# A change to a kernel

A Trainium2 kernel in raw Bass. Each change is traced through the code before it is run; then its result is given, and at the end why.

## The inputs

From the reference program:

~~~python
D_MODEL = 1024
BATCH = 1
SEQ = 256
DEPTH = 2
GRID_W = 64
CTX_LEN = 256
HEAD_DIM = 128
N_Q_HEADS = D_MODEL // HEAD_DIM
N_KV_HEADS = 2
GQA_GROUP = N_Q_HEADS // N_KV_HEADS
Q_BLOCK = 128
ROPE_THETA = 10000.0
ROPE_AXIS_DIM = HEAD_DIM // 2
ATTN_SCALE = HEAD_DIM ** -0.5
D_HYENA = D_MODEL
HYENA_ORDER = 2
HYENA_BANDS = 16
HYENA_EMB = 1 + 2 * HYENA_BANDS
HYENA_FILTER_HIDDEN = 64
SHORT_CONV = 3
DECAY_TARGET = 1e-2
FAST_DECAY_PCT = 0.3
SLOW_DECAY_PCT = 1.5
MIN_DECAY = math.log(DECAY_TARGET) / FAST_DECAY_PCT
MAX_DECAY = math.log(DECAY_TARGET) / SLOW_DECAY_PCT
D_FNET = D_MODEL
FNET_GROUPS = 4
FNET_GROUP_DIM = D_FNET // FNET_GROUPS
D_FF = 4 * D_MODEL
N_BRANCH = 3
N_MOD = 6
Q_W = N_Q_HEADS * HEAD_DIM
KV_W = N_KV_HEADS * HEAD_DIM
HY_W = (HYENA_ORDER + 1) * D_HYENA
OFF_Q = 0
OFF_K = OFF_Q + Q_W
OFF_V = OFF_K + KV_W
OFF_HY = OFF_V + KV_W
OFF_FN = OFF_HY + HY_W
OFF_G = OFF_FN + D_FNET
D_IN = OFF_G + N_BRANCH * D_MODEL
ALPHA = (2 * DEPTH) ** 0.25
~~~

The reference program's inputs, by name, type and shape:

~~~text
x: float32 [1, 256, 1024]
c: float32 [1, 1024]
ctx: float32 [1, 256, 1024]
c_ctx: float32 [1024]
w_ada: float32 [2, 1024, 6144]
b_ada: float32 [2, 6144]
w_in: float32 [2, 1024, 8704]
b_in: float32 [2, 8704]
conv_w: float32 [2, 3, 3072]
conv_b: float32 [2, 3072]
hy_w1: float32 [2, 33, 64]
hy_b1: float32 [2, 64]
hy_freq1: float32 [2, 64]
hy_w2: float32 [2, 64, 64]
hy_b2: float32 [2, 64]
hy_freq2: float32 [2, 64]
hy_w3: float32 [2, 64, 4096]
hy_skip: float32 [2, 2, 1024]
q_gain: float32 [2, 128]
k_gain: float32 [2, 128]
w_att_o: float32 [2, 1024, 1024]
w_hy_o: float32 [2, 1024, 1024]
w_fn_o: float32 [2, 1024, 1024]
w_out: float32 [2, 1024, 1024]
b_out: float32 [2, 1024]
ln1_g: float32 [2, 1024]
ln1_b: float32 [2, 1024]
w_mlp1: float32 [2, 1024, 4096]
b_mlp1: float32 [2, 4096]
w_mlp2: float32 [2, 4096, 1024]
b_mlp2: float32 [2, 1024]
ln2_g: float32 [2, 1024]
ln2_b: float32 [2, 1024]
~~~

## The kernel

This version passes the check below. Parts that the changes do not touch are left out, as marked.

~~~python
import math
from contextlib import ExitStack
import numpy as np
import concourse.bass as bass
from concourse import mybir
F32 = mybir.dt.float32
F32R = mybir.dt.float32r
ALU = mybir.AluOpType
ACT = mybir.ActivationFunctionType
AX = mybir.AxisListType
P = 128
D = 1024
NC = D // P
S = 256
T = 2 * S
DEPTH = 2
# ... lines 17 to 21 left out
OFF_K = D
OFF_V = OFF_K + NKV * HEAD
OFF_HY = OFF_V + NKV * HEAD
OFF_FN = OFF_HY + 3 * D
OFF_G = OFF_FN + D
D_IN = OFF_G + 3 * D
UC = 256
UW = NC * UC
NG = D // UC
BANDS = 16
EMB = 1 + 2 * BANDS
FH = 64
# ... lines 34 to 44 left out
VEC = {}
# ... lines 46 to 50 left out
    VEC[_name] = _at
    _at += _n
NVEC = _at
# ... lines 54 to 72 left out
def ada(l, js):
    out, js = [], list(js)
    for n, j in enumerate(js):
        out.append([("ada", l, j)] + ([("adaT", l, js[n - 1])] if n else []))
    if js:
        out.append([("adaT", l, js[-1])])
    return out
def filters(l, cg, o):
    return [[(k, l, cg, o)] for k in ("K0", "K1", "KN")]
def hyena(l, fills):
    streams = (0, 1) if l == 0 else (1,)
    fills = list(fills)
    def units(cg):
        return [("hy", l, cg, part) for part in (2, 0, 1)]
    first = units(0)
    out = [first[0]] + woven(halves(*first[1:]), [[]] + (filters(l, 0, 0) if l else [[]]))
    gates = {0: [], 1: [], 2: [], 3: [0, 1]} if l == 0 else {0: [0], 1: [1], 2: [], 3: [2, 3]}
    for cg in range(NG):
        pieces = halves(*(units(cg + 1) if cg + 1 < NG else []), *[("gate", l, 1, j) for j in gates[cg]])
        n = len(fills) // (NG - cg)
        mine, fills = fills[:n], fills[n:]
        both = []
        for m in range(max(len(pieces), len(mine))):
            both += pieces[m:m + 1] + mine[m:m + 1]
        for o in range(2):
            z = [[(k, l, cg, x, o) for k in "TFI"] for x in streams]
            nk = (l, cg, 1) if o == 0 else (l, cg + 1, 0)
            kk = filters(*nk) if nk[1] < NG and nk != (0, 0, 1) else [[], [], []]
            split = [[("hsplit", l, cg, x)] if o else [] for x in streams]
            if len(z) == 2:
                groups = [[z[0][0], z[1][0]], [z[0][1]], kk[0], [z[1][1]], [z[0][2]] + split[0], kk[1], [z[1][2]],
                          kk[2] + split[1]]
            else:
                groups = [[z[0][0]], [z[0][1]], kk[0], [z[0][2]] + split[0], kk[1], kk[2]]
            half = len(both) // 2
            out += woven(both[half * o:half * (o + 1) if o == 0 else None], groups)
    assert not fills
    return out
def fourier(l, fills):
    streams = (0, 1) if l == 0 else (1,)
    more = [("gate", l, 1, 2)] if l == 0 else []
    last = [("gate", l, 1, 3)] if l == 0 else []
# ... lines 115 to 119 left out
    for g in range(1, NG):
        groups = [[(k, l, g, x)] for k in ("S1", "S2") for x in streams]
        groups = [groups[0] + groups[1], groups[2] + groups[3]] if l == 0 else groups
        out += woven(pieces[g - 1], groups)
    return out
def attention(l, fills):
    out = [("k", l), ("proj", l, 2, 0), ("KR1", l), ("v", l), ("gate", l, 2, 2), ("KR2", l), ("proj", l, 2, 1),
           ("KR3", l), ("q", l, 0), ("gate", l, 2, 3), ("QR", l, 0), ("proj", l, 2, 2), ("proj", l, 2, 3)]
    items = ITEMS[l]
    per = len(items) // 4
    groups = [[] for _ in range(len(items) + 3)]
    for n, it in enumerate(items):
        groups[n].append(("SC",) + it)
        groups[n + 1].append(("SN",) + it)
        groups[n + 2].append(("TP",) + it)
        groups[n + 3].append(("PV",) + it)
    fills = list(fills)
    for j in range(4):
        if j < 3:
            mine = halves(("q", l, j + 1)) + [[("QR", l, j + 1)]]
        else:
            mine = halves(("gate", l, 0, 0), ("gate", l, 0, 1))
        n = len(fills) // (4 - j)
        mine, fills = mine + fills[:n], fills[n:]
        gr = groups[j * per:(j + 1) * per] if j < 3 else groups[j * per:]
        if j < 3 and l:
            out += mine[0] + gr[0] + mine[1] + gr[1] + mine[2]
            out += woven(mine[3:], gr[2:])
        else:
            out += woven(mine, gr)
    out.append(("xback", l))
# ... lines 151 to 175 stand in the diff
    for c in range(NC):
        if c + 1 < NC:
            out.append(("hb1", l, which, c + 1))
        out.append(("hb2", l, which, c))
    return out
def mlp(l):
# ... lines 182 to 186 left out
    def down(g):
        for j in range(4):
            out.append(("mlp2", l, g, j))
    up(0)
    up(1)
    down(0)
    up(2)
# ... lines 194 to 200 stand in the diff
    out += woven([x for p in zip(ada(0, range(8)) + [[]]) for x in p],
                 [[], [("f1", 0)], [("f1", 1)], [("f2", 0)], [("f2", 1)]] + filters(0, 0, 0) + filters(0, 0, 1))
# ... lines 203 to 222 stand in the diff
ITEM_NO = {it: n for its in ITEMS for n, it in enumerate(its)}
# ... lines 224 to 234 stand in the diff
UNIT_NO = {s: n for n, s in enumerate(UNITS)}
AUXES = [s for s in SCHEDULE if s[0] in AUX]
AUX_NO = {s: n for n, s in enumerate(AUXES)}
SPLITS = [s for s in UNITS if s[0] != "ada"]
SPLIT_NO = {s: n for n, s in enumerate(SPLITS)}
EC_NO = {s: n for n, s in enumerate([s for s in SCHEDULE if s[0] in ("K1", "F")])}
Z_NO = {s: n for k in "TFI" for n, s in enumerate([s for s in SCHEDULE if s[0] == k])}
# ... lines 242 to 253 left out
def build_program(nc, a, out_dram):
    es = ExitStack()
    with es:
        def sb(name, shape, dt=F32):
            return es.enter_context(nc.sbuf_tensor(name, shape, dt))
# ... lines 259 to 263 left out
        hh = sb("hh", [P, NC, T], F32R)
        hl = sb("hl", [P, NC, T], F32R)
# ... lines 266 to 269 left out
        st = sb("st", [P, 4, T])
        cons = sb("cons", [P, NCON])
        vecs = sb("vecs", [P, DEPTH, NVEC])
        mods = sb("mods", [P, DEPTH, 6 * NC, 2])
        scale1 = sb("scale1", [P, DEPTH, 2, NC, 2])
        gateb = sb("gateb", [P, DEPTH, 2, NC, 2])
# ... lines 276 to 281 stand in the diff
        hx = sb("hx", [P, 1536])
        ksc = sb("ksc", [P, 2, 2])
        small = sb("small", [P, 48])
        inner = ExitStack()
        s2 = inner.enter_context(nc.sbuf_tensor("s2", [P, 2 * NC * T], F32))
# ... lines 287 to 290 left out
        aux = es.enter_context(nc.psum_tensor("aux", [P, 2, 2, T], F32))
# ... lines 292 to 297 left out
        xback_in = sem("xback_in")
        x_kept = sem("x_kept")
        hi_made = sem("hi_made")
        lo_made = sem("lo_made")
        unit_summed = sem("unit_summed")
        aux_summed = sem("aux_summed")
        act_step_done = sem("act_step_done")
        dve_step_done = sem("dve_step_done")
# ... lines 306 to 312 stand in the diff
            return cons[0:parts, CON[name]:CON[name] + n]
        def vec(l, name, i=0, parts=P):
            return vecs[0:parts, l, VEC[name] + i:VEC[name] + i + 1]
        fwd = con("hy_fwd", 4 * P).rearrange("p (c a k) -> p c a k", c=2, a=2)
        inv = con("hy_inv", 4 * P).rearrange("p (c a k) -> p c a k", c=2, a=2)
        fcs = con("fnet", 4 * S).rearrange("p (k c n) -> p k c n", k=2, c=2)
# ... lines 319 to 321 left out
        ident = con("ident", P)
        ones = con("ones", P)
        XI = s2[:, 2048:2048 + NC * T].rearrange("p (c t) -> p c t", c=NC)
# ... lines 325 to 342 left out
        def gates(l, b, j):
            at = (1040 if b == 1 else 5120) + 1024 * (j % 2)
            if b == 1 and l:
                at = 1040 + 1024 * j - S
# ... lines 347 to 350 left out
        K = xs[:, 0:1024].rearrange("p (g t) -> p g t", g=2)
        V = xs[:, 1024:2048].rearrange("p (t n) -> p t n", t=4)
        PR = [xs[:, 2048:2560], xs[:, 2560:3072], s2[:, 7168:7680], s2[:, 7680:8192]]
        bv = hx[0:1, 1024:1024 + NKV * HEAD]
        PT = [xs[:, 3072 + 512 * b:3584 + 512 * b].rearrange("p (k q) -> p k q", k=4) for b in (0, 1)]
        QG = [s2[:, 1024 * b:1024 * (b + 1)].rearrange("p (i t) -> p i t", i=2) for b in (0, 1)]
        QSQ = s2[:, 2048:3072].rearrange("p (i t) -> p i t", i=2)
        RT = s2[:, 3072:4096].rearrange("p (k i t) -> p k i t", k=2, i=2)
        DG = s2[:, 4096:5120].rearrange("p (k t) -> p k t", k=8)
# ... lines 360 to 367 stand in the diff
            return (0, 1) if l == 0 else (1,)
        def toks(l):
            return range(4) if l == 0 else range(2, 4)
        def tok(s):
            return slice(s * S, s * S + S)
        def hidden(g):
            return (oh, ol) if g % 2 == 0 else (bh, bl)
        def acts(step):
            return ACT_ENDS[AT[step]]
        def dves(step):
            return DVE_ENDS[AT[step]]
# ... lines 379 to 386 left out
        def _(sp):
            for u in range(len(UNITS)):
                if u >= RAW:
                    if UNITS[u - RAW] in SPLIT_NO:
                        sp.wait_ge(hi_made, SPLIT_NO[UNITS[u - RAW]] + 1)
                        sp.wait_ge(lo_made, SPLIT_NO[UNITS[u - RAW]] + 1)
# ... lines 393 to 396 left out
        def _(pool):
            pool.dma_start(cvec[:], a["ct"]).then_inc(vec_in, 16)
            pool.dma_start(vecs[:], a["vecs"]).then_inc(vec_in, 16)
# ... lines 400 to 403 left out
            pool.dma_start(XI, a["xt"]).then_inc(x_in, 16)
            for n, s in enumerate(SCHEDULE):
                if s[0] == "f2" and s[1] == 1 or s[0] == "hprep" and s[1]:
                    l = 0 if s[0] == "f2" else s[1]
                    if l:
                        pool.wait_ge(dve_step_done, dves(("hb2", l, 0, NC - 1)))
                        pool.wait_ge(unit_summed, units(("mlp2", l - 1, 3, 3)))
                        pool.wait_ge(x_kept, 16)
# ... lines 412 to 419 left out
                    pool.wait_ge(aux_summed, auxes(("KN", l, NG - 1, 1)))
                    pool.wait_ge(dve_step_done, dves(("K0", l, NG - 1, 1)))
                    pool.dma_start(bv, a["bv"][:, l]).then_inc(bv_in, 16)
# ... lines 423 to 435 stand in the diff
            def wait_operands(s, k):
                kind, l = s[0], s[1]
                x = 1
                if kind == "proj" and s[2] == 1:
                    pe.wait_ge(dve_step_done, dves(("hsplit", l, k // 2, x)))
                elif kind == "proj" and s[2] == 2:
                    pe.wait_ge(dve_step_done, dves(("S2", l, k // 2, x)))
                elif kind == "proj":
                    pe.wait_ge(dve_step_done, dves(("PV", l, k, x, 1)))
                elif kind == "out":
                    pe.wait_ge(dve_step_done, dves(("msplit", l, k // 2)))
                elif kind == "mlp1":
                    pe.wait_ge(dve_step_done, dves(("hb2", l, 1, k)))
                elif kind == "mlp2":
                    pe.wait_ge(dve_step_done, dves(("msq", l, s[2], k // 2)))
                else:
                    pe.wait_ge(dve_step_done, dves(("hb2", l, 0, k)))
            def open_unit(s):
                u = UNIT_NO[s]
                if s in SPLIT_NO:
                    pe.wait_ge(lo_made, SPLIT_NO[s] + 1)
# ... lines 457 to 487 left out
            def chunk(s, i):
# ... lines 489 to 494 left out
                mh, ml, cs = hh, hl, cols(l)
# ... lines 496 to 499 left out
                elif kind == "k":
                    cs = slice(0, T)
# ... lines 502 to 519 left out
            def aux_step(s):
                kind, l = s[0], s[1]
                n = AUX_NO[s]
                A = bank(s)
# ... lines 524 to 529 left out
                if kind == "adaT":
                    pe.wait_ge(act_step_done, acts(("ada",) + s[1:]))
# ... lines 532 to 541 left out
                elif kind == "K0":
                    _, _, cg, o = s
                    pe.wait_ge(act_step_done, acts(("f2", l)))
                    pe.wait_ge(w3_in[o], 16 * (NG * l + cg + 1))
# ... lines 546 to 561 left out
                elif kind == "T":
# ... lines 563 to 568 left out
                    for par in range(2):
                        for i in range(2):
                            src = z[:, i, tok(st_)].rearrange("p (t a) -> p a t", a=2)[:, par]
# ... lines 572 to 593 left out
                elif kind == "S2":
                    _, _, g, st_ = s
                    pe.wait_ge(act_step_done, acts(("S1", l, g, st_)))
# ... lines 597 to 616 left out
                elif kind == "KR2":
                    pe.wait_ge(dve_step_done, dves(("KR1", l)))
# ... lines 619 to 625 left out
                elif kind == "SC":
                    _, _, h, st_, qc = s
                    pe.wait_ge(dve_step_done, dves(("QR", l, h // 2)))
                    pe.wait_ge(dve_step_done, dves(("KR3", l)))
                    at = st_ * S + qc * P
# ... lines 631 to 633 left out
                elif kind == "TP":
                    _, _, h, st_, qc = s
                    pe.wait_ge(dve_step_done, dves(("SN",) + s[1:]))
                    for kc in range(4 if st_ else 2):
                        last = nc.tensor.transpose(A[:, 0, kc * P:kc * P + P], PR[ITEM_NO[s[1:]] % 4][:, kc * P:kc * P + P], ident)
                elif kind == "PV":
                    _, _, h, st_, qc = s
                    pe.wait_ge(act_step_done, acts(("TP",) + s[1:]))
                    pe.wait_ge(act_step_done, acts(("v", l)))
                    n = 4 if st_ else 2
# ... lines 644 to 667 stand in the diff
                    chunk(s[1], 0)
                elif s[0] == "ada":
                    ada_unit(s)
                elif s[0] == "v":
# ... lines 672 to 680 left out
        def _(act):
            act_fn = nc.scalar.activation
            done = {"chain": 0}
            def link(ins):
                ins.then_inc(act_chain, 1)
                done["chain"] += 1
                act.wait_ge(act_chain, done["chain"])
            def hi(s):
# ... lines 689 to 693 left out
                act_fn(wh[:, n % 2], raw[:, u % RAW], ACT.Copy).then_inc(hi_made, 1)
            def part(s):
                kind = s[0]
                l = s[1] if len(s) > 1 else 0
                cs = cols(l)
# ... lines 699 to 703 left out
                elif kind in AUX:
                    act.wait_ge(aux_summed, auxes(s))
                    A = bank(s)
# ... lines 707 to 714 left out
                elif kind == "adaT":
                    j = s[2]
                    for i in range(2):
                        last = act_fn(mods[:, l, 2 * j + i], A[:, 0, 2 * i:2 * i + 2], ACT.Identity,
                                      bias=vec(l, "b_ada", 2 * j + i))
                        if i == 0:
                            last.then_inc(act_chain, 1)
                            done["chain"] += 1
                    act.wait_ge(act_chain, done["chain"])
                elif kind == "hy":
# ... lines 725 to 728 left out
                    for i in range(2):
                        c = NC * part_ + 2 * cg + i
                        act_fn(hyu[cg % 2][:, part_, i, cs], g[i][:, cs], ACT.Identity,
                               scale=vec(l, "conv_w", 3 * NC + c), bias=convb[:, l, c:c + 1]).then_inc(act_chain, 1)
                        last = act_fn(pad[:, i, n0:n1, 1:S + 1],
                                      g[i][:, cs].rearrange("p (s t) -> p s t", t=S), ACT.Identity,
                                      bias=vec(l, "b_in", OFF_HY // P + c))
                    done["chain"] += 2
                    act.wait_ge(act_chain, done["chain"])
                elif kind == "gate":
# ... lines 739 to 743 left out
                    elif b == 1:
                        act.wait_ge(dve_step_done, dves(("hsplit", l, NG - 2, 1)))
                    elif b == 2:
                        act.wait_ge(dve_step_done, dves(("hsplit", l, NG - 1, 1)))
                    else:
                        act.wait_ge(dve_step_done, dves(("proj", l, 2, NG - 1)))
                    G = gates(l, b, j)
                    for i in range(2):
                        last = act_fn(G[:, i, cs], g[i][:, cs], ACT.Sigmoid,
                                      bias=vec(l, "b_in", OFF_G // P + NC * b + 2 * j + i))
                elif kind == "fn":
                    gr = s[2]
                    if gr == 0:
                        act.wait_ge(dve_step_done, dves(("hsplit", l, NG - 1, 1)))
                    for i in range(2):
                        last = act_fn(pf[gr % 2][:, i, cs], g[i][:, cs], ACT.Identity,
                                      bias=vec(l, "b_in", OFF_FN // P + 2 * gr + i))
                elif kind in ("k", "q"):
                    if kind == "k":
                        c0, dst, gain, cs = OFF_K // P, K, vec(l, "k_gain"), slice(0, T)
                        act.wait_ge(aux_summed, auxes(("S2", l, NG - 1, 1)))
                        gb = NH
                    else:
# ... lines 767 to 769 left out
                        if j >= 2:
                            act.wait_ge(aux_summed, auxes(("SC", l, 2 * j - 3, 1, 1)))
                    for i in range(2):
                        act_fn(QSQ[:, i, cs], g[i][:, cs], ACT.Square,
                               bias=vec(l, "b_in", c0 + i)).then_inc(act_chain, 1)
                        done["chain"] += 1
                        last = act_fn(dst[:, i, cs], g[i][:, cs], ACT.Identity, scale=gain,
                                      bias=gainb[:, l, gb + i:gb + i + 1])
                    act.wait_ge(act_chain, done["chain"])
# ... lines 779 to 781 left out
                elif kind == "mlp1":
                    _, _, gr, j = s
                    act.wait_ge(dve_step_done, dves(SCHEDULE[AT[s] - 1]))
                    for i in range(2):
                        last = act_fn(st[:, i, cs], g[i][:, cs], ACT.Relu, bias=vec(l, "b_mlp1", 8 * gr + 2 * j + i))
                elif kind == "msq":
                    _, _, gr, j = s
                    if gr >= 2 and j == 0:
                        act.wait_ge(unit_summed, units(("mlp2", l, gr - 2, 3)))
                    if gr == 0 and j == 0:
                        act.wait_ge(unit_summed, units(("proj", l, 0, NG - 1)))
# ... lines 793 to 800 left out
                elif kind in ("K1", "F"):
# ... lines 802 to 805 left out
                    if kind == "K1":
                        last.then_inc(act_chain, 1)
                        done["chain"] += 1
                        last = act_fn(ksd, ksd, ACT.Square)
                        act.wait_ge(act_chain, done["chain"])
# ... lines 811 to 821 left out
                elif kind == "hsplit":
                    _, _, cg, st_ = s
                    act.wait_ge(dve_step_done, dves(("I", l, cg, st_, 1)))
                    if cg == 0 and st_ == streams(l)[0] and l:
                        act.wait_ge(unit_summed, units(("mlp2", l - 1, 2, 3)))
                    last = act_fn(oh[:, 2 * cg:2 * cg + 2, tok(st_)], hyu[cg % 2][:, 2, :, tok(st_)], ACT.Copy)
                elif kind == "S1":
                    _, _, gr, st_ = s
                    act_fn(xcs[st_][:, :, 0], A[:, :, 0:S], ACT.Copy, scale=1.0 / S).then_inc(act_chain, 1)
                    done["chain"] += 1
                    last = act_fn(xcs[st_][:, :, 1], A[:, :, S:T], ACT.Copy, scale=-1.0 / S)
                    act.wait_ge(act_chain, done["chain"])
                elif kind == "S2":
                    _, _, gr, st_ = s
                    if gr == 0 and st_ == streams(l)[0]:
                        act.wait_ge(unit_summed, units(("proj", l, 1, NG - 1)))
# ... lines 838 to 841 left out
                elif kind == "QR":
                    j = s[2]
                    t0 = toks(l)[0]
# ... lines 845 to 847 left out
                elif kind == "SC":
# ... lines 849 to 853 left out
                    last = act_fn(PR[n][:, keys], A[:, 0, keys], ACT.Exp, bias=nbias[n],
                                  scale=rq[h // 2 % 2][:, col:col + 1], accum_out=rsum[n])
# ... lines 856 to 859 left out
                elif kind == "PV":
                    _, _, h, st_, qc = s
                    if h == 0:
                        act.wait_ge(unit_summed, units(("proj", l, 2, NG - 1)))
                    at = st_ * S + qc * P
                    last = act_fn(oh[:, h, at:at + P], A[:, 0, 0:P], ACT.Copy)
                elif kind == "msplit":
                    _, _, j = s
                    if j == 0:
                        act.wait_ge(unit_summed, units(("gate", l, 0, NG - 1)))
# ... lines 870 to 896 stand in the diff
                    ahead = UNITS[UNIT_NO[s] + 2]
                    if ahead in SPLIT_NO:
                        hi(ahead)
                if s[0] in ACT_PART:
                    part(s)
        @block.vector
        def _(dve):
            v = nc.vector
            done = {"chain": 0, "parts": 0}
            def link(ins):
                ins.then_inc(dve_chain, 1)
                done["chain"] += 1
                dve.wait_ge(dve_chain, done["chain"])
            def also(ins):
                ins.then_inc(dve_chain, 1)
                done["chain"] += 1
            def own(step=None):
                if done["chain"]:
                    dve.wait_ge(dve_chain, done["chain"])
                if done["parts"]:
                    dve.wait_ge(dve_step_done, done["parts"])
            def lo(s):
                u, n = UNIT_NO[s], SPLIT_NO[s]
# ... lines 920 to 925 stand in the diff
                cs = cols(l)
                if kind in UNIT:
                    u = UNIT_NO[s]
# ... lines 929 to 932 left out
                elif kind in AUX:
                    dve.wait_ge(aux_summed, auxes(s))
                    A = bank(s)
# ... lines 936 to 940 left out
                elif kind == "coefA":
                    dve.wait_ge(act_step_done, acts(("adaT", l, 7)))
                    for j in range(2):
                        b, n, gn = (VEC["b_in"], NH, "q_gain") if j == 0 else (VEC["b_in"] + OFF_K // P, NKV, "k_gain")
                        also(v.tensor_scalar(gainb[:, l, j * NH:j * NH + n], vecs[:, l, b:b + n], vec(l, gn), None,
                                             ALU.mult))
                    b = VEC["b_in"] + OFF_HY // P
                    also(v.tensor_tensor(convb[:, l], vecs[:, l, b:b + 3 * NC],
                                         vecs[:, l, VEC["conv_w"] + 3 * NC:VEC["conv_w"] + 6 * NC], ALU.mult))
                    own()
# ... lines 951 to 963 stand in the diff
                        dve.wait_ge(aux_summed, auxes(("f2", 1)))
                    else:
                        dve.wait_ge(unit_summed, units(("mlp2", l - 1, 3, 3)))
                    also(v.memset(pad[:, :, :, 0:1], 0.0))
# ... lines 968 to 994 stand in the diff
                    u_ = hyu[cg % 2]
                    n0, n1 = (0, 2) if l == 0 else (1, 2)
                    src = lambda i, k: pad[:, i, n0:n1, k:k + S]
                    w = lambda i, k: vec(l, "conv_w", 3 * NC * k + NC * part_ + 2 * cg + i)
                    dst = lambda i: u_[:, part_, i, cs].rearrange("p (s t) -> p s t", t=S)
# ... lines 1000 to 1024 left out
                elif kind == "msplit":
                    _, _, j = s
                    dve.wait_ge(act_step_done, acts(s))
                    last = v.tensor_tensor(hl[:, 2 * j:2 * j + 2, cs], M[:, 2 * j:2 * j + 2, cs],
                                           hh[:, 2 * j:2 * j + 2, cs].bitcast(F32), ALU.subtract)
                elif kind == "out":
                    _, _, j = s
                    if j == 0:
                        dve.wait_ge(xback_in, 16 * (l + 1))
                    residual(l, 0, j, lambda i: g[i])
# ... lines 1035 to 1042 stand in the diff
                    dve.wait_ge(act_step_done, acts(s))
                    h, lo_ = hidden(gr)
                    last = v.tensor_tensor(lo_[:, 2 * j:2 * j + 2, cs], st[:, 2:4, cs],
                                           h[:, 2 * j:2 * j + 2, cs].bitcast(F32), ALU.subtract)
                elif kind == "mlp2":
                    _, _, gr, j = s
                    for i in range(2):
                        c = 2 * j + i
                        if gr == 0:
                            last = v.tensor_copy(M[:, c, cs], g[i][:, cs])
                        else:
                            last = v.tensor_tensor(M[:, c, cs], g[i][:, cs], M[:, c, cs], ALU.add)
# ... lines 1055 to 1060 stand in the diff
                elif kind in ("f1", "f2"):
                    n = "1" if kind == "f1" else "2"
                    src = A[0:FH, 0, 0:S]
                    ar, rn = farg
# ... lines 1065 to 1073 left out
                elif kind == "K0":
                    _, _, cg, o = s
                    dve.wait_ge(dec_in[cg % 2], 16 * (NG // 2 * l + cg // 2 + 1))
# ... lines 1077 to 1090 left out
                elif kind in ("K1", "F"):
                    dve.wait_ge(act_step_done, acts(s))
                    U = kf[:, s[3]] if kind == "K1" else hub[Z_NO[s] % 2]
# ... lines 1094 to 1096 left out
                    ins = v.tensor_tensor(flat(U[:, 1]), ec, A[:, 1], ALU.subtract)
# ... lines 1098 to 1143 left out
                elif kind in ("KR3", "QR"):
                    X2 = K if kind == "KR3" else QG[s[2] % 2]
                    R_ = A[:, 0 if kind == "KR3" else 1].rearrange("p (i t) -> p i t", i=2)
                    if kind == "QR":
                        dve.wait_ge(act_step_done, acts(s))
                        t0 = toks(l)[0]
# ... lines 1150 to 1165 left out
                elif kind == "SN":
                    _, _, h, st_, qc = s
                    dve.wait_ge(act_step_done, acts(("SC",) + s[1:]))
                    keys = slice(0, T) if st_ else slice(0, S)
                    n = ITEM_NO[s[1:]] % 4
                    link(v.reciprocal(rinv[n], rsum[n]))
                    last = v.tensor_scalar(PR[n][:, keys], PR[n][:, keys], rinv[n], None, ALU.mult)
                elif kind == "PV":
                    _, _, h, st_, qc = s
                    dve.wait_ge(act_step_done, acts(s))
# ... lines 1176 to 1200 stand in the diff
                m = 5 if which else 2
                for i in range(2):
                    c = 2 * j + i
                    for x in streams(l):
                        also(v.tensor_scalar(st[:, i, tok(x)], y(i)[:, tok(x)], mods[:, l, m * NC + c, x:x + 1],
                                             gateb[:, l, which, c, x:x + 1], ALU.mult, ALU.add))
                own()
                cs = cols(l)
                v.scalar_tensor_tensor(out=X[:, 2 * j:2 * j + 2, cs], in0=X[:, 2 * j:2 * j + 2, cs], scalar=ALPHA,
                                       in1=st[:, 0:2, cs], op0=ALU.mult, op1=ALU.add).then_inc(dve_step_done, 1)
                done["parts"] += 1
# ... lines 1212 to 1221 stand in the diff
        con[:x.shape[0], CON[name]:CON[name] + x.shape[1]] = x
    t = np.arange(S).reshape(P, 2).T
    ang = np.pi * (2 * np.arange(P)[None, None, :] + 1) * t[:, :, None] / T
# ... lines 1225 to 1246 left out
    lo, hi = math.log(1e-2) / 0.3, math.log(1e-2) / 1.5
# ... lines 1248 to 1252 left out
    kind, l = s[0], s[1]
# ... lines 1254 to 1262 left out
def kernel(**inputs):
# ... lines 1264 to 1270 left out
    vecs = np.zeros((P, DEPTH, NVEC), np.float32)
    for l in range(DEPTH):
        for name, at in VEC.items():
# ... lines 1274 to 1279 left out
    con, emb, decay = constants()
# ... lines 1281 to 1301 left out
~~~

## The check

Each version is built for the chip and then run in the instruction-level simulator with its race detector on. The run must end, and the outputs must be finite and agree with the reference within bounds. A version can fail by a data race, a semaphore race, a deadlock, NaN or inf, wrong values, a read of memory that it has not written, or a refusal by the build. The simulator fills memory that was never written with NaN and refuses most reads of bytes that still belong to an earlier tile.

## Change 1, to the kernel above

~~~diff
--- before.py
+++ after.py
@@ -151,25 +151,27 @@
     out += [("proj", l, 0, 0), ("gate", l, 0, 2), ("proj", l, 0, 1), ("gate", l, 0, 3), ("msplit", l, 0),
             ("msplit", l, 1), ("proj", l, 0, 2), ("msplit", l, 2), ("proj", l, 0, 3), ("msplit", l, 3)]
     return out
-def norm(l, which, fills):
-    groups = [[("lnm", l, which)], [("lnv", l, which)], [("lnb", l, which)]]
-    out = groups[0]
-    n = len(fills)
-    for c in range(NC):
-        out = out + [("lnd", l, which, c), ("lnsq", l, which, c)]
-        if c % 2 and fills:
-            out += fills.pop(0)
-    out += groups[1]
-    for _ in range(2):
-        if fills:
-            out += fills.pop(0)
-    out += groups[2]
-    for c in range(NC):
-        out += [("lnn", l, which, c), ("lnx", l, which, c)]
-        if fills:
-            out += fills.pop(0)
-    for f in fills:
-        out += f
+def closing(l, which):
+    u = [("mlp2", l, 3, j) if which else ("out", l, j) for j in range(4)]
+    at = (l, which)
+    out = [u[0], u[1], ("lna",) + at, ("half", u[2]), ("lnp",) + at]
+    for q in (0, 1):
+        out += [("lnd",) + at + (q,), ("lnsq",) + at + (q,)]
+    out += [u[2], ("lnd",) + at + (2,), ("lnsq",) + at + (2,), ("lnf",) + at, u[3]]
+    out += [("lnd",) + at + (3,), ("lnsq",) + at + (3,), ("lnm",) + at, ("lnr",) + at]
+    if at == (DEPTH - 1, 1):
+        for c in range(NC):
+            out += [("lnn",) + at + (c,), ("lnx",) + at + (c,)]
+        return out
+    to = (l, 1) if which == 0 else (l + 1, 0)
+    for c in range(NC + 1):
+        if c < NC:
+            out.append(("lnn",) + at + (c,))
+        if c:
+            out.append(("hb2",) + to + (c - 1,))
+        if c < NC:
+            out.append(("hn",) + to + (c,))
+    out += [("lnx",) + at + (c,) for c in range(NC)]
     return out
 def modulated(l, which):
     out = [("hb1", l, which, 0)]
@@ -194,7 +196,6 @@
     down(1)
     up(3)
     down(2)
-    down(3)
     return out
 def schedule():
     out = [("silu",)]
@@ -203,20 +204,17 @@
     out += [("coefA", 0)] + modulated(0, 0)
     for l in range(DEPTH):
         out.append(("hprep", l))
-        out += hyena(l, ada(0, range(8, 24)) + ada(1, range(4)) if l == 0 else [])
+        out += hyena(l, ada(0, range(8, 24)) + ada(1, range(4)) if l == 0 else ada(1, range(14, 20)))
         out += fourier(l, [])
-        out += attention(l, [])
-        if l == 0:
-            out.append(("coefB", 0))
-        out += [("out", l, j) for j in range(NG)]
-        out += norm(l, 0, ada(1, range(4, 14)) if l == 0 else [])
+        out += attention(l, ada(1, range(4, 14)) if l == 0 else ada(1, range(20, 24)))
+        out.append(("coefB", l))
         if l == 0:
             out.append(("coefA", 1))
-        out += modulated(l, 1)
+        out += closing(l, 0)
         out += mlp(l)
-        out += norm(l, 1, ada(1, range(14, 24)) if l == 0 else [])
+        out += closing(l, 1)
         if l + 1 < DEPTH:
-            out += [("coefB", 1), ("xout", l)] + modulated(l + 1, 0)
+            out.append(("xout", l))
     return out
 ITEMS = [[(l, h, x, qc) for h in range(NH) for x in ((0, 1) if l == 0 else (1,)) for qc in range(2)]
          for l in range(DEPTH)]
@@ -224,11 +222,11 @@
 SCHEDULE = schedule()
 UNIT = ("ada", "hy", "gate", "proj", "fn", "k", "v", "q", "out", "mlp1", "mlp2")
 AUX = ("f1", "f2", "K0", "K1", "KN", "T", "F", "I", "S1", "S2", "KR1", "KR2", "KR3", "QR", "SC", "TP", "PV",
-       "lnm", "lnv", "lnb", "adaT")
+       "lnp", "lnm", "adaT")
 ACT_PART = ("silu", "ada", "adaT", "hy", "gate", "fn", "k", "v", "q", "mlp1", "f1", "f2", "K1", "KN", "T", "F", "I",
-            "S1", "S2", "KR1", "QR", "SC", "TP", "PV", "lnv", "lnsq", "lnx", "hb2", "msplit", "msq", "hsplit")
+            "S1", "S2", "KR1", "QR", "SC", "TP", "PV", "lnm", "lnr", "lnsq", "lnx", "hn", "hb2", "msplit", "msq", "hsplit")
 DVE_PART = ("silu", "hy", "proj", "out", "mlp1", "mlp2", "f1", "f2", "K0", "K1", "KN", "F", "I", "S2", "KR1", "KR2",
-            "KR3", "QR", "SC", "SN", "PV", "lnm", "lnd", "lnv", "lnb", "lnn", "hb1", "hb2", "msplit", "msq",
+            "KR3", "QR", "SC", "SN", "PV", "lna", "lnp", "lnd", "lnf", "lnm", "lnr", "lnn", "hb1", "hb2", "msplit", "msq",
             "hsplit", "coefA", "coefB", "hprep")
 AT = {s: n for n, s in enumerate(SCHEDULE)}
 UNITS = [s for s in SCHEDULE if s[0] in UNIT]
@@ -276,6 +274,7 @@
         gainb = sb("gainb", [P, DEPTH, NH + NKV])
         convb = sb("convb", [P, DEPTH, 3 * NC])
         cvec = sb("cvec", [P, NC, 2])
+        fold = sb("fold", [P, NC])
         csig = sb("csig", [P, NC, 2])
         fh2 = sb("fh2", [FH, DEPTH, S])
         arow = sb("arow", [2, 2, UC])
@@ -306,7 +305,7 @@
         act_chain = sem("act_chain")
         dve_chain = sem("dve_chain")
         stored = sem("stored")
-        x_kept_dram = nc.dram_tensor("x_kept_dram", (P, NC, T), F32, kind="Internal").ap()
+        x_kept_dram = nc.dram_tensor("x_kept_dram", (P, NC, S), F32, kind="Internal").ap()
         X = xs[:, :].rearrange("p (c t) -> p c t", c=NC)
         M = ms[:, :].rearrange("p (c t) -> p c t", c=NC)
         def con(name, n, parts=P):
@@ -360,8 +359,14 @@
         rk = small[:, 0:8]
         rq = [small[:, 8:16], small[:, 16:24]]
         nmax, nbias, rsum, rinv = [[small[:, 24 + 4 * k + n:25 + 4 * k + n] for n in range(4)] for k in range(4)]
-        lnr = small[:, 40:44]
+        warm = small[:, 40:41]
         ksn = small[:, 44:46]
+        pairs = hx[:, 0:1024].rearrange("p (i t) -> p i t", i=2)
+        ln_mean, ln_off, ln_rstd = st[:, 2], st[:, 0], st[:, 3]
+        def hbuf(l, which, c):
+            if (l, which) == (0, 0):
+                return st[:, c % 4]
+            return (st[:, 1], st[:, 2], pairs[:, 0], pairs[:, 1])[c % 4]
         def cols(l):
             return slice(0, T) if l == 0 else slice(S, T)
         def streams(l):
@@ -423,13 +428,17 @@
                 elif s[0] == "xback":
                     l = s[1]
                     pool.wait_ge(dve_step_done, dves(("PV", l, NH - 1, 1, 1)))
-                    pool.dma_start(X, a["xt"] if l == 0 else x_kept_dram).then_inc(xback_in, 16)
+                    if l == 0:
+                        pool.dma_start(X, a["xt"]).then_inc(xback_in, 16)
+                    else:
+                        pool.dma_start(X[:, :, S:T], x_kept_dram).then_inc(xback_in, 16)
                 elif s[0] == "xout":
                     pool.wait_ge(act_step_done, acts(("lnx", s[1], 1, NC - 1)))
-                    pool.dma_start(x_kept_dram, X).then_inc(x_kept, 16)
-            pool.wait_ge(act_step_done, acts(("lnx", DEPTH - 1, 1, NC - 1)))
-            pool.dma_start(out_dram, X[:, :, S:T]).then_inc(stored, 16)
-            pool.wait_ge(stored, 16)
+                    pool.dma_start(x_kept_dram, X[:, :, S:T]).then_inc(x_kept, 16)
+            for c in range(1, NC, 2):
+                pool.wait_ge(act_step_done, acts(("lnx", DEPTH - 1, 1, c)))
+                pool.dma_start(out_dram[:, c - 1:c + 1], X[:, c - 1:c + 1, S:T]).then_inc(stored, 16)
+            pool.wait_ge(stored, 16 * (NC // 2))
         @block.tensor
         def _(pe):
             mm = nc.tensor.matmul
@@ -644,24 +653,24 @@
                     for kc in range(n):
                         last = mm(A[:, 0, 0:P], V[:, kc, h // 4 * P:h // 4 * P + P], PT[ITEM_NO[s[1:]] % 2][:, kc],
                                   start=(kc == 0), stop=(kc == n - 1))
+                elif kind == "lnp":
+                    pe.wait_ge(dve_step_done, dves(("lna",) + s[1:]))
+                    for i in range(2):
+                        last = mm(A[:, 0, cols(l)], ones, pairs[:, i, cols(l)], start=(i == 0), stop=(i == 1))
                 elif kind == "lnm":
-                    which = s[2]
-                    for c in range(NC):
-                        pe.wait_ge(dve_step_done, dves(("mlp2", l, 3, c // 2) if which else ("out", l, c // 2)))
-                        last = mm(A[:, 0, cols(l)], ones, X[:, c, cols(l)], start=(c == 0), stop=(c == NC - 1))
-                elif kind == "lnv":
-                    which = s[2]
-                    for c in range(NC):
-                        pe.wait_ge(act_step_done, acts(("lnsq", l, which, c)))
-                        for t in toks(l):
-                            last = mm(A[:, 0, t:t + 1], M[:, c, t * P:t * P + P], ones[:, 0:1],
-                                      start=(c == 0 and t == toks(l)[0]), stop=(c == NC - 1),
-                                      skip_group_check=True)
-                elif kind == "lnb":
-                    which = s[2]
-                    pe.wait_ge(dve_step_done, dves(("lnv", l, which)))
-                    for t in toks(l):
-                        last = mm(A[:, 0, t * P:t * P + P], ones, st[:, 3, t * P:t * P + P], start=True, stop=True)
+                    at, cs = s[1:], cols(l)
+                    pe.wait_ge(dve_step_done, dves(("lnd",) + at + (2,)))
+                    for c in (4, 5):
+                        mm(A[:, 0, cs], ones, X[:, c, cs], start=(c == 4), stop=False)
+                    pe.wait_ge(dve_step_done, dves(("lnf",) + at))
+                    for c in (0, 1):
+                        mm(A[:, 1, cs], ones, M[:, c, cs], start=(c == 0), stop=False)
+                    pe.wait_ge(dve_step_done, dves(("lnd",) + at + (3,)))
+                    for c in (6, 7):
+                        mm(A[:, 0, cs], ones, X[:, c, cs], start=False, stop=(c == 7))
+                    pe.wait_ge(act_step_done, acts(("lnsq",) + at + (3,)))
+                    for c in (6, 7):
+                        last = mm(A[:, 1, cs], ones, M[:, c, cs], start=False, stop=(c == 7))
                 last.then_inc(aux_summed, 1)
             for n, s in enumerate(SCHEDULE):
                 if s[0] == "half":
@@ -870,27 +879,49 @@
                     act.wait_ge(dve_step_done, dves(("proj", l, 0, j)))
                     last = act_fn(hh[:, 2 * j:2 * j + 2, cs], M[:, 2 * j:2 * j + 2, cs], ACT.Copy)
                 elif kind == "lnsq":
-                    _, _, which, c = s
-                    act.wait_ge(dve_step_done, dves(("lnd", l, which, c)))
-                    last = act_fn(M[:, c, cs], X[:, c, cs], ACT.Square)
-                elif kind == "lnv":
-                    t0 = toks(l)[0]
-                    last = act_fn(lnr[:, t0:4], A[:, 0, t0:4], ACT.Sqrt, scale=1.0 / D, bias=con("epsln", 1))
+                    q = s[3]
+                    if q == 0:
+                        act_fn(warm, con("epsln", 1), ACT.Sqrt)
+                    act.wait_ge(dve_step_done, dves(("lnd",) + s[1:]))
+                    last = act_fn(M[:, 2 * q:2 * q + 2, cs], X[:, 2 * q:2 * q + 2, cs], ACT.Square)
+                elif kind == "lnm":
+                    last = act_fn(st[:, 1, cs], A[:, 0, cs], ACT.Square, scale=1.0 / D)
+                elif kind == "lnr":
+                    act.wait_ge(dve_step_done, dves(("lnm",) + s[1:]))
+                    last = act_fn(ln_rstd[:, cs], ln_rstd[:, cs], ACT.Sqrt, bias=con("epsln", 1))
                 elif kind == "lnx":
                     _, _, which, c = s
                     n = "ln2" if which else "ln1"
-                    act.wait_ge(dve_step_done, dves(("lnn", l, which, c)))
+                    if (l, which) == (DEPTH - 1, 1):
+                        act.wait_ge(dve_step_done, dves(("lnn", l, which, c)))
+                    cs = slice(S, T) if which else cs
                     last = act_fn(X[:, c, cs], X[:, c, cs], ACT.Identity, scale=vec(l, n + "_g", c),
                                   bias=vec(l, n + "_b", c))
+                elif kind == "hn":
+                    _, _, which, c = s
+                    act.wait_ge(dve_step_done, dves(("lnn", l, 0, c) if which else ("lnn", l - 1, 1, c)))
+                    if c >= 4:
+                        act.wait_ge(dve_step_done, dves(("hb2", l, which, c - 4)))
+                    for x in (streams(l) if which else (0, 1)):
+                        if x == 1 and (not which or l == 0):
+                            last.then_inc(act_chain, 1)
+                            done["chain"] += 1
+                        last = act_fn(hbuf(l, which, c)[:, tok(x)], X[:, c, tok(x)], ACT.Identity,
+                                      scale=scale1[:, l, which, c, x:x + 1],
+                                      bias=mods[:, l, 3 * which * NC + c, x:x + 1])
                 elif kind == "hb2":
                     _, _, which, c = s
                     if c == 0 and which:
                         act.wait_ge(unit_summed, units(("out", l, NG - 1)))
                     elif c == 0 and l:
                         act.wait_ge(unit_summed, units(("mlp1", l - 1, 3, 3)))
-                    act.wait_ge(dve_step_done, dves(("hb1", l, which, c)))
+                    if (l, which) == (0, 0):
+                        act.wait_ge(dve_step_done, dves(("hb1", l, which, c)))
+                    else:
+                        act.wait_ge(act_step_done, acts(("hn", l, which, c)))
+                        act.wait_ge(act_chain, done["chain"])
                     full = slice(0, T) if not which else cs
-                    last = act_fn(hh[:, c, full], st[:, c % 4, full], ACT.Copy)
+                    last = act_fn(hh[:, c, full], hbuf(l, which, c)[:, full], ACT.Copy)
                 last.then_inc(act_step_done, 1)
             for s in SCHEDULE:
                 if s[0] in UNIT and UNIT_NO[s] + 2 < len(UNITS):
@@ -920,6 +951,17 @@
                 dve.wait_ge(hi_made, n + 1)
                 v.tensor_tensor(wl[:, n % 2], raw[:, u % RAW], wh[:, n % 2].bitcast(F32),
                                 ALU.subtract).then_inc(lo_made, 1)
+            def with_norm(l, which, ln, n):
+                g, b = [vecs[:, ln, VEC[n + k]:VEC[n + k] + NC] for k in ("_g", "_b")]
+                for x in range(2):
+                    own()
+                    scale, shift = scale1[:, l, which, :, x], mods[:, l, 3 * which * NC:3 * which * NC + NC, x]
+                    link(v.tensor_tensor(fold[:], scale, b, ALU.mult))
+                    also(v.tensor_tensor(shift, shift, fold[:], ALU.add))
+                    last = v.tensor_tensor(scale, scale, g, ALU.mult)
+                    if x == 0:
+                        also(last)
+                return last
             def part(s):
                 kind = s[0]
                 l = s[1] if len(s) > 1 else 0
@@ -951,13 +993,17 @@
                     also(v.tensor_tensor(convb[:, l], convb[:, l],
                                          vecs[:, l, VEC["conv_b"]:VEC["conv_b"] + 3 * NC], ALU.add))
                     last = v.tensor_scalar(scale1[:, l, 0], mods[:, l, NC:2 * NC], 1.0, None, ALU.add)
+                    if l:
+                        also(last)
+                        last = with_norm(l, 0, l - 1, "ln2")
                 elif kind == "coefB":
                     dve.wait_ge(act_step_done, acts(("adaT", l, 23)))
                     for m, n in ((2, "b_out"), (5, "b_mlp2")):
                         for x in range(2):
                             also(v.tensor_tensor(gateb[:, l, m // 3, :, x], mods[:, l, m * NC:(m + 1) * NC, x],
                                                  vecs[:, l, VEC[n]:VEC[n] + NC], ALU.mult))
-                    last = v.tensor_scalar(scale1[:, l, 1], mods[:, l, 4 * NC:5 * NC], 1.0, None, ALU.add)
+                    also(v.tensor_scalar(scale1[:, l, 1], mods[:, l, 4 * NC:5 * NC], 1.0, None, ALU.add))
+                    last = with_norm(l, 1, l, "ln1")
                 elif kind == "hprep":
                     if l == 0:
                         dve.wait_ge(act_step_done, acts(("f2", 1)))
@@ -968,27 +1014,21 @@
                     last = v.memset(pad[:, :, :, S + 1:S + 2], 0.0)
                 elif kind == "hb1":
                     _, _, which, c = s
-                    if which == 0 and l == 0 and c == 0:
+                    if c == 0:
                         dve.wait_ge(x_in, 16)
-                    elif c == 0:
-                        dve.wait_ge(act_step_done, acts(("lnx", l, 0, 0) if which else ("lnx", l - 1, 1, 0)))
-                    if not (which == 0 and l == 0):
-                        dve.wait_ge(act_step_done, acts(("lnx", l, 0, c) if which else ("lnx", l - 1, 1, c)))
                     if c >= 4:
                         dve.wait_ge(act_step_done, acts(("hb2", l, which, c - 4)))
-                    ss = (0, 1) if which == 0 else streams(l)
-                    for x in ss:
-                        src = XI if (l, which) == (0, 0) else X
-                        ins = v.tensor_scalar(st[:, c % 4, tok(x)], src[:, c, tok(x)], scale1[:, l, which, c, x:x + 1],
-                                              mods[:, l, 3 * which * NC + c, x:x + 1], ALU.mult, ALU.add)
-                        if x != ss[-1]:
-                            also(ins)
-                    last = ins
+                    for x in range(2):
+                        last = v.tensor_scalar(hbuf(l, which, c)[:, tok(x)], XI[:, c, tok(x)],
+                                               scale1[:, l, which, c, x:x + 1], mods[:, l, c, x:x + 1],
+                                               ALU.mult, ALU.add)
+                        if x == 0:
+                            also(last)
                 elif kind == "hb2":
                     _, _, which, c = s
                     dve.wait_ge(act_step_done, acts(s))
                     full = slice(0, T) if not which else cs
-                    last = v.tensor_tensor(hl[:, c, full], st[:, c % 4, full], hh[:, c, full].bitcast(F32),
+                    last = v.tensor_tensor(hl[:, c, full], hbuf(l, which, c)[:, full], hh[:, c, full].bitcast(F32),
                                            ALU.subtract)
                 elif kind == "hy":
                     _, _, cg, part_ = s
@@ -1035,8 +1075,6 @@
                     return
                 elif kind == "mlp1":
                     dve.wait_ge(act_step_done, acts(s))
-                    if AT[s] and SCHEDULE[AT[s] - 1][0] == "msq":
-                        pass
                     last = v.tensor_tensor(st[:, 2:4, cs], st[:, 0:2, cs], st[:, 0:2, cs], ALU.mult)
                 elif kind == "msq":
                     _, _, gr, j = s
@@ -1055,6 +1093,8 @@
                         if i == 0 or gr == 3:
                             also(last)
                     if gr == 3:
+                        if j == 0:
+                            dve.wait_ge(act_step_done, acts(("lnx", l, 0, NC - 1)))
                         own()
                         residual(l, 1, j, lambda i: M[:, 2 * j + i])
                         return
@@ -1176,25 +1216,31 @@
                     at = st_ * S + qc * P
                     last = v.tensor_tensor(ol[:, h, at:at + P], A[:, 0, 0:P], oh[:, h, at:at + P].bitcast(F32),
                                            ALU.subtract)
+                elif kind == "lna":
+                    last = v.tensor_tensor(pairs[:, :, cs], X[:, 0:2, cs], X[:, 2:4, cs], ALU.add)
+                elif kind == "lnp":
+                    last = v.tensor_scalar(ln_mean[:, cs], A[:, 0, cs], 2.0 / D, None, ALU.mult)
+                elif kind == "lnd":
+                    for c in (2 * s[3], 2 * s[3] + 1):
+                        last = v.tensor_tensor(X[:, c, cs], X[:, c, cs], ln_mean[:, cs], ALU.subtract)
+                        if c % 2 == 0:
+                            also(last)
+                elif kind == "lnf":
+                    dve.wait_ge(act_step_done, acts(("lnsq",) + s[1:] + (2,)))
+                    link(v.tensor_tensor(M[:, 0:2, cs], M[:, 0:2, cs], M[:, 2:4, cs], ALU.add))
+                    last = v.tensor_tensor(M[:, 0:2, cs], M[:, 0:2, cs], M[:, 4:6, cs], ALU.add)
                 elif kind == "lnm":
-                    last = v.tensor_scalar(st[:, 0, cs], A[:, 0, cs], 1.0 / D, None, ALU.mult)
-                elif kind == "lnd":
-                    c = s[3]
-                    last = v.tensor_tensor(X[:, c, cs], X[:, c, cs], st[:, 0, cs], ALU.subtract)
-                elif kind == "lnv":
+                    also(v.tensor_scalar(ln_off[:, cs], A[:, 0, cs], 1.0 / D, None, ALU.mult))
                     dve.wait_ge(act_step_done, acts(s))
-                    t0 = toks(l)[0]
-                    link(v.reciprocal(lnr[:, t0:4], lnr[:, t0:4]))
-                    for t in toks(l):
-                        last = v.tensor_scalar(st[:, 3, t * P:t * P + P], ident, lnr[:, t:t + 1], None, ALU.mult)
-                        if t < 3:
-                            also(last)
-                elif kind == "lnb":
-                    last = v.tensor_copy(st[:, 1, cs], A[:, 0, cs])
+                    last = v.scalar_tensor_tensor(out=ln_rstd[:, cs], in0=A[:, 1, cs], scalar=1.0 / D,
+                                                  in1=st[:, 1, cs], op0=ALU.mult, op1=ALU.subtract)
+                elif kind == "lnr":
+                    dve.wait_ge(act_step_done, acts(s))
+                    last = v.reciprocal(ln_rstd[:, cs], ln_rstd[:, cs])
                 elif kind == "lnn":
                     c = s[3]
-                    dve.wait_ge(act_step_done, acts(("lnsq", l, s[2], c)))
-                    last = v.tensor_tensor(X[:, c, cs], X[:, c, cs], st[:, 1, cs], ALU.mult)
+                    link(v.tensor_tensor(X[:, c, cs], X[:, c, cs], ln_off[:, cs], ALU.subtract))
+                    last = v.tensor_tensor(X[:, c, cs], X[:, c, cs], ln_rstd[:, cs], ALU.mult)
                 last.then_inc(dve_step_done, 1)
                 done["parts"] += 1
             def residual(l, which, j, y):
@@ -1212,10 +1258,14 @@
             for s in SCHEDULE:
                 if s[0] in UNIT and UNIT_NO[s] + 2 < len(UNITS):
                     ahead = UNITS[UNIT_NO[s] + 2]
-                    if ahead in SPLIT_NO:
+                    if ahead in SPLIT_NO and not (s[0] in ("out", "mlp2") and s[-1] == 3 and s[2] == 3):
                         lo(ahead)
                 if s[0] in DVE_PART:
                     part(s)
+                if s[0] == "lnd" and s[3] == 3:
+                    u = UNIT_NO[("mlp2", s[1], 3, 3) if s[2] else ("out", s[1], 3)]
+                    if u + 2 < len(UNITS):
+                        lo(UNITS[u + 2])
 def constants():
     con = np.zeros((P, NCON), np.float64)
     def put(name, x):
~~~

### Trace

1. The diff in order.
   - `norm` becomes `closing`, with steps lna, lnp, lnd/lnsq by pair q, lnf, lnm, lnr, lnn, hn and lnx. `down(3)` moves out of `mlp`.
   - `schedule` moves the ada fills, coefB and coefA. The kind lists change.
   - New SBUF tile `fold`. `x_kept_dram` shrinks to S columns.
   - `warm`, `pairs` (hx 0:1024), `ln_mean` (st 2), `ln_off` (st 0), `ln_rstd` (st 3) and `hbuf` are added.
   - Pool DMAs are narrowed, and the output goes out in four DMAs.
   - PE gets lnp and a new lnm. ACT gets lnsq, lnm, lnr, hn, and changes to lnx and hb2.
   - DVE gets `with_norm`, hb1, the new ln parts, one wait in mlp2, and a deferred `lo`.

2. Arithmetic of the new norm. lna makes X0+X2 and X1+X3. lnp sums both pairs over partitions, and DVE scales by `2.0 / D`, which is the mean m' of features 0..511. lnd subtracts m' from all eight chunks, so chunks 0..3 now sum to about zero. PE lnm sums only chunks 4, 5, 6, 7 into `A[:, 0]`. Is that the full sum? Yes, because chunks 0..3 contribute zero up to rounding. `A[:, 1]` gets M0 and M1 after lnf folded M2..M5 into them, then M6 and M7: all eight squares. Variance is `A1/D - (A0/D)^2`, then eps, sqrt and reciprocal. lnn subtracts the offset and multiplies. The formula closes.

3. PSUM groups in lnm. `aux` is [P,2,2,512] fp32, so A[:,0] and A[:,1] are one 2 KiB bank each. The start at c==4 clears bank 0's bits and the start at c==0 clears bank 1's. No start clears the other group, which the Trainium skill's PSUM page would make fatal. Closes.

4. Closing order: u0, u1, lna, half u2, lnp, lnd/lnsq 0 and 1, u2, lnd/lnsq 2, lnf, u3, lnd/lnsq 3, lnm, lnr. Residuals of u2 and u3 write st 0:2; `ln_mean` is st 2, so it survives to lnd 3. `ln_off` (st 0) is written in DVE lnm after the residual of u3. ACT lnm writes st 1 after `aux_summed`, and PE lnm waited `lnd` 3, which follows that residual. DVE lnm reads st 1 after `acts(s)`. Closes.

5. M in the mlp2 case: residual j reads M[2j:2j+2]. lnsq q writes only that pair, after `dves(lnd q)`, which follows residual q. lnf waits lnsq 2, and ACT's counter covers 0 and 1. PE lnm waits lnf, lnd 3 and lnsq 3. Closes.

6. ACT and DVE both read `A[:, 0]` in lnm. ACT waits `aux_summed` and runs Square. DVE waits the same count and issues `also(v.tensor_scalar(ln_off[:, cs], A[:, 0, cs]...` before `dve.wait_ge(act_step_done, acts(s))`. The two reads are unordered. By the Trainium skill's PSUM page, two engines reading one bank and quadrant together collide on silicon. Both are reads, so no value depends on their order, and the check is a simulator with a race detector. Whether it counts read against read as a bank conflict is not shown. This stays the open risk.

7. hn and hb2. Trip c=0: lnn 0, hn 0 (ACT waits `lnn` 0) into st 1. By then DVE has finished with st 1. c=1: lnn 1, hb2 0, hn 1 into st 2, whose last reader was lnd 3. c=2 and 3 use pairs, whose reader PE lnp finished long before. c=4: hn waits DVE hb2 0, then reuses st 1. c=7 uses pairs[1] and waits hb2 3. `ln_off` and `ln_rstd` sit in st 0 and 3, outside hbuf. ACT hb2 waits hn and the chain for the x=0 half. With l=1, which=1 there is one stream and no chain increment, matching the condition. Closes.

8. Deadlock around hb2? DVE order is lnn c, then hb2 c-1; ACT order is hb2 c-1, then hn c. ACT hb2 c-1 needs hn c-1, which needs lnn c-1. All point backwards.

9. lnx loses its lnn wait except in the last closing. hn c waited lnn c on the same queue, and lnx stands after every hn. ACT's hb2 parts wait for every hn and stand before every lnx, so X's overwrite follows hn's read. DVE's next X write is the residual of mlp2 group 3, which has the new wait on lnx(l,0,7). After which=1, xout waits lnx 7 and pool's hprep waits `x_kept`. Some hyena buffer definitions are left out, but printed hprep writes only pad, formerly in no need of lnx.

10. Folding. hn applies scale1 and shift to unscaled normalised X, so gain and bias must be in them. `with_norm` makes shift += scale*b, then scale *= g, with `link` before scale is overwritten and `own` before `fold` is reused. coefA(1) folds ln2 of layer 0; coefB(l) folds ln1 of l. Fills: ada(1,0..3) in hyena 0, 4..13 in attention 0, so coefA's wait on adaT 7 is satisfiable. 14..19 in hyena 1 and 20..23 in attention 1 precede coefB(1). All 24 appear once.

11. Weave. attention with l=1 has mine = two halves, QR, then fills; `woven(mine[3:], gr[2:])` takes the fills. No ada falls between a half and its unit there. In hyena one may, as for layer 0: the ada takes unit u-1 and the half waits only on u-2. Closes.

12. Deferred `lo`. At out 3 or mlp2 (3,3), DVE skips it and runs it after lnd 3. ACT still makes hi at the unit, and PE needs that tile only two units on. PE lnm needs DVE lnd 3, issued before the `lo`. The last layer's u+2 is guarded. No cycle.

13. mlp1's ACT wait on `SCHEDULE[AT[s] - 1]` now names lnx 7, which has no DVE part. `DVE_ENDS` is indexed by position, so it must count through such entries. Its build is left out. hb2 7 is then covered.

14. DRAM: (P,NC,S) matches X[:, :, S:T] on both DMAs. lnx for which=1 writes S:T only; stream 0 goes on through hn into hh over the full T. Output uses four DMAs, waits lnx 1, 3, 5, 7 and ends at 64. `pairs` ends at 1024, where `bv` begins. `warm` is never read.

15. Weighing. Dataflow, counts and arithmetic close. The riskiest new access is the shared read of `A[:, 0]` in lnm: data-safe because both sides read, and the next PE write presumably waits both parts, on a line left out. The forecast is a pass, with a bank conflict as the main alternative.

Verdict before the run: it passes the check (chance of passing: 71 in 100).

### Result

The version failed with a data race.

~~~text
PsumBankConflict: PSUM bank conflict (core 0): DVE READ(aux) and the earlier Activation READ(aux) both use PSUM bank 4, partitions 0-31, and nothing orders them: the earlier instruction is Activation instruction #512 and engine DVE is only synchronized with Activation instructions through #511.
Prior Instruction I-13599 : ACT Activation wait:S[aux_summed]>=235 out=[dt.float32@st_set+512:[[2048, 128], [1, 512]]] in=[dt.float32@aux_set:[[2048, 128], [1, 512]], 0, 0.0009765625, 0] func=ActivationFunctionType.Square  update:S[act_step_done]++1
Current Instruction I-17010 : DVE TensorScalarPtr wait:S[dve_step_done]>=239 out=[dt.float32@st_set:[[2048, 128], [1, 512]]] in=[dt.float32@aux_set:[[2048, 128], [1, 512]], 0.0009765625] op0=AluOpType.mult reverse0=False op1=AluOpType.bypass reverse1=False apply_transpose=False is_tensor_scalar_addr=False is_scalar_tensor_tensor=False is_tensor_tensor_scan=False negate_second_output=False  update:S[dve_chain]++1
~~~

## Trying a fix

Trace step 6 found this fault and left it as the open risk. ACT's Square into `st[:, 1]`, ACT instruction #512, and DVE's scaling into `ln_off` are the two reads of PSUM bank 4; DVE had synchronized only through #511. A repair must place `acts(s)` before DVE's first read.

~~~diff
--- before.py
+++ after.py
@@ -1231,6 +1231,6 @@
                     last = v.tensor_tensor(M[:, 0:2, cs], M[:, 0:2, cs], M[:, 4:6, cs], ALU.add)
                 elif kind == "lnm":
+                    dve.wait_ge(act_step_done, acts(s))
                     also(v.tensor_scalar(ln_off[:, cs], A[:, 0, cs], 1.0 / D, None, ALU.mult))
-                    dve.wait_ge(act_step_done, acts(s))
                     last = v.scalar_tensor_tensor(out=ln_rstd[:, cs], in0=A[:, 1, cs], scalar=1.0 / D,
                                                   in1=st[:, 1, cs], op0=ALU.mult, op1=ALU.subtract)
~~~

With the wait first, both DVE reads of `aux` follow ACT's Square. No count changes, and ACT's lnm part needs nothing of DVE's lnm part, so no cycle arises. The other new PSUM step, lnp, has only a DVE reader. What remains is a fault that the stop at the first `lnm` hid: the reuse of `pairs`, the later `lnx` writes, or a wait on a left-out line. The printed orders close, so a pass is likelier. Chance of passing: 80 in 100.

The patched version passed the check.

The run confirms that moving the one wait is enough for the check; the patched version was not run on a chip. The patch cures the fault. It gives up only the overlap of ACT's Square with DVE's scaling into `ln_off`, which is the collision itself, and keeps the whole change. The try said that a repair must place `acts(s)` before DVE's first read; that is too strict. The two reads need an order, and it may run either way: ACT's Square could instead wait for the completion of DVE's scaling into `ln_off`.

## Why change 1 failed

The rule that decides the case comes from the message and from the Trainium skill's page on PSUM: two different engines on one bank and quadrant collide, reads against reads included. Before the change DVE was the only reader in `lnm`; in `lnv` ACT alone read `A`.

A chip would be harmed too when the reads overlap: the same page measures this pair as raising `PSUM_COLLISION`. This kernel on a chip: not run.

The trace in hindsight. Step 6 went wrong. It found the exact pair and cited the PSUM page, then set the finding aside: "Both are reads, so no value depends on their order", and "Whether it counts read against read as a bank conflict is not shown." The page says colliding readers mostly get wrong data, so values do depend on it, and the result shows that the check reports such a pair of reads as a bank conflict. The order of the two DVE lines, with the wait second, was enough to forecast the failure. Step 15 repeated the error as "data-safe because both sides read".

Step 2 holds: the two pair sums cover chunks 0 to 3, so 2/D gives the mean of those 512 features. Step 13 is an inference: it says that `DVE_ENDS` must count through entries without a DVE part and then treats `hb2` 7 as covered, while the building of that table is not printed. The patched version passed with that wait unchanged.

To carry over. When a change lets ScalarE and VectorE both read a fresh matmul result, check that one engine's read waits for the other's completion; two unordered reads of one PSUM bank and quadrant by different engines are a conflict, and a wait placed after the read does not order that read.
